# A change to a kernel

A Trainium2 kernel in raw Bass. Each change is traced through the code before it is run; then its result is given, and at the end why.

## The inputs

From the reference program:

~~~python
D_MODEL = 1024
BATCH = 1
SEQ = 2048
DEPTH = 1
DEC_BATCH = 8
DEC_SEQ = 4
PAST_LEN = 2048
PAGE_SIZE = 128
W_GROUP = D_MODEL // 4
D_MIX = 4 * W_GROUP
N_HEADS = 4
HEAD_DIM = W_GROUP // N_HEADS
N_IN_COLS = 9 * W_GROUP
CONV_A = 4
CONV_B = 3
RGLRU_C = 8.0
POOL_WINDOWS = (2, 4, 8, 16)
POOL_BUF = max(POOL_WINDOWS) - 1
POOL_GROUP = W_GROUP // len(POOL_WINDOWS)
D_FF = 4 * D_MODEL
Q_BLOCK = 128
SB_BIAS_INIT = -7.0
ALPHA = (2.0 * DEPTH) ** 0.25
BETA = (8.0 * DEPTH) ** -0.25
LN_EPS = 1e-5
kernel_name = "hybrid_parallel_heads_decode_step"
~~~

The reference program's inputs, by name, type and shape:

~~~text
x_prompt: float32 [1, 2048, 1024]
x_sample: float32 [8, 4, 1024]
cache_k: float32 [1, 160, 128, 4, 64]
cache_v: float32 [1, 160, 128, 4, 64]
state_rglru_h: float32 [1, 8, 256]
state_conv_a: float32 [1, 8, 3, 256]
state_conv_b: float32 [1, 8, 2, 256]
state_pool: float32 [1, 8, 15, 256]
page_table: int32 [8, 16]
ln_in_g: float32 [1024]
ln_in_b: float32 [1024]
w_in: float32 [1, 1024, 2304]
conv_a_w: float32 [1, 4, 256]
conv_a_b: float32 [1, 256]
lru_wa: float32 [1, 4, 64, 64]
lru_ba: float32 [1, 256]
lru_wx: float32 [1, 4, 64, 64]
lru_bx: float32 [1, 256]
lru_lambda: float32 [1, 256]
conv_b_w: float32 [1, 3, 256]
sb_bias: float32 [1, 4]
pool_w: float32 [1, 4, 64, 64]
pool_scale: float32 [1, 256]
w_out: float32 [1, 1024, 1024]
ln1_g: float32 [1, 1024]
ln1_b: float32 [1, 1024]
w_ff1: float32 [1, 1024, 4096]
w_ff2: float32 [1, 4096, 1024]
ln2_g: float32 [1, 1024]
ln2_b: float32 [1, 1024]
~~~

## The kernel

This version passes the check below. Parts that the changes do not touch are left out, as marked.

~~~python
from contextlib import ExitStack, contextmanager
import numpy as np
import concourse.bass as bass
from concourse import mybir
F32 = mybir.dt.float32
F32R = mybir.dt.float32r
I32 = mybir.dt.int32
ACT = mybir.ActivationFunctionType
ALU = mybir.AluOpType
P = 128
D = 1024
KT = D // P
SEQ = 2048
DECB, DECT = 8, 4
SMP = DECB * DECT
TOK = SEQ + SMP
# ... lines 17 to 19 left out
NR = BLK // ROW
# ... lines 21 to 35 left out
HD = 64
NH = 4
PAGE = 128
NPG = 16
PAST = NPG * PAGE
RING = 4
# ... lines 42 to 44 left out
CHW = 512
# ... lines 46 to 50 left out
X_AT = 0
# ... lines 52 to 54 left out
BUFA, BUFB, BUFP = 3, 2, 15
WINDOWS = (2, 4, 8, 16)
XA, GA, XB, GB, GC, Q, K, V, XP = range(9)
ORDER = [(g, c) for g in (XA, GA, XB, GC, GB, XP, K, V, Q) for c in (0, 1)]
AT = {gc: n for n, gc in enumerate(ORDER)}
# ... lines 60 to 95 left out
def tile_at(n):
    kind, b, q, i = step_at(n)
# ... lines 98 to 109 left out
PRE = KT + 2
N_STEPS = PRE + NB * STEPS_B - KT
CH = SEQ // CHW
SETS = [(c, h, a) for c in range(CH) for h in range(NH) for a in range(c, -1, -1)]
N_SETS, N_UNITS = len(SETS), 4 * len(SETS)
FIRST = [SETS.index((c, h, c)) for c in range(CH) for h in range(NH)]
# ... lines 116 to 122 stand in the diff
        SLOT_AT[base_of(_b) + 8 + _j] = ALONE + sum(SHARE[:_b]) + _j
ROWS2 = (1, 2, 4, 6)
# ... lines 125 to 148 left out
B_IN = [16 * (3 * (n + 1) + (n + 1) // NB) for n in range(2 * NB)]
D_IN = [16 * (n // 2 + 1 + 2 * len([m for m in range(n % 2, n + 1, 2) if m % NB == NB - 1])) for n in range(2 * NB)]
# ... lines 151 to 157 stand in the diff
    return p if p < GRP else SLOT_OF.get(p, p % 2)
def last_p_step(p):
# ... lines 160 to 162 left out
def p_taus(j, half):
    tau = 2 * (j - 78) + half
    return [tau] if 0 <= tau < ALONE else []
V_AT_STEP = {78: 0, 81: 1, 83: 2}
# ... lines 167 to 174 stand in the diff
        return (N_P + N_STEPS - 3 + m) % 3
    return last_bank(0, m - 1) if m else 3
def unit(t):
    v, i = divmod(t, 4)
    c, h, a = SETS[v]
    return v, i, CHW if a < c else (i + 1) * P, a == c
def build(nc, x_all, w_all, pvec, lnp, rows2, gates_a, gates_x, poolw, sbh, sbr, masks, ident_d, ck, cv, ptab,
          st_h, st_a, st_b, st_p, y_out, kv_out, so_out):
    ctx = ExitStack()
    with ctx:
        def sb(name, shape, dt=F32, stack=ctx):
            return stack.enter_context(nc.sbuf_tensor(name, shape, dt))
        def sb_at(name, shape, dt, mod, stack=ctx):
            short = (mod - (nc.sbuf_base + 31) // 32 * 32) % LINES
            if short:
                sb(f"before_{name}", [P, short // 4], F32, stack)
            return sb(name, shape, dt, stack)
        def sem(name):
# ... lines 193 to 200 stand in the diff
        whl = [sb_at(f"w_hi_lo_{n}", [P, WT], F32R, W_AT[n]) for n in range(2)]
        pv = sb("pv", [P, 2, NPV])
        ln_gb = sb("ln_gb", [P, 4, KT])
        mask = sb("mask", [P, DECT + 32])
        hs = sb("hs", [P, 2, DECB])
        bias_h = sb("bias_h", [P, NH + 1])
        nbias_h = sb("nbias_h", [P, NH + 1])
# ... lines 208 to 266 left out
        with ExitStack() as e:
# ... lines 268 to 274 left out
            ptb = sb("ptb", [1, DECB * NPG], I32, e)
# ... lines 276 to 295 stand in the diff
            with ExitStack() as e4:
                wsp = sb("wT_sample", [P, NPG, DECB, 16], F32, e4)
                yrow = sb("y_rows", [P, 2, 2 * P], F32, e4)
                wnw = sb("w_new", [SMP, DECB, 16], F32, e4)
                ycs = sb("ycs", [P, 2, SMP], F32, e4)
# ... lines 301 to 306 left out
            ytm = sb("y_low_part", [HD, CHW], F32, e)
            ych = sb("y_head", [HD, CHW], F32, e)
            with ExitStack() as e3:
                nat3 = sb("nat3", [P, NR, D], F32, e3)
            with ExitStack() as e3:
                pg = sb("pages", [P, RING, 4 * 2 * P], F32, e3)
# ... lines 313 to 358 left out
        s_pt = sem("page_table_in")
# ... lines 360 to 365 stand in the diff
        s_used, s_vused = sem("k_pages_used"), sem("v_pages_used")
        s_zd, s_sns = sem("z_new_done"), sem("sn_sample_made")
        s_sscan, s_ws, s_wsT, s_wsc = sem("sample_scan"), sem("w_sample_made"), sem("w_sample_transposed"), sem("wT_sample_copied")
        s_yzero, s_vac, s_yrow, s_ysel = sem("y_rows_zeroed"), sem("y_sample_summed"), sem("y_rows_copied"), sem("y_rows_paired")
# ... lines 370 to 380 stand in the diff
        s_yh, s_yl = sem("y_hi_made"), sem("y_lo_made")
# ... lines 382 to 385 left out
        s_row, s_out, s_so = sem("row_scaled"), sem("y_stored"), sem("state_stored")
# ... lines 387 to 394 left out
        def place_free(eng, other, b, k):
            i = k // 2
            if b == NB - 1 and k < 2:
                for n in (2, 3):
                    eng.wait_ge(s_t1st[n], 16 * (NB - 1))
            if b == NB - 1 and i >= 2:
                eng.wait_ge(s_t1st[i - 2], 16 * NB)
                eng.wait_ge(other, b * KT + k - 3)
            elif b:
                eng.wait_ge(s_t1st[i], 16 * b)
                eng.wait_ge(other, (b - 1) * KT + k + 1)
# ... lines 406 to 425 stand in the diff
                self.eng, self.sem, self.base, self.n = eng, sem, 0, 0
            def up(self, ins):
                ins.then_inc(self.sem, 1)
                self.n += 1
            def sync(self):
                wait_apart(self.eng, self.sem, self.base + self.n)
# ... lines 432 to 444 left out
        def _(sp):
# ... lines 446 to 519 left out
            def load_q(w):
                c, h = divmod(w, NH)
                stored(Q, h // 2, c)
                rows = proj_d[AT[Q, h // 2], HD * (h % 2):HD * (h % 2) + HD, c * CHW:(c + 1) * CHW]
                if w:
                    sp.wait_ge(s_qlo, w)
                for half in range(2):
                    sp.dma_start(qst[HD * half:HD * half + HD, :], rows).then_inc(s_qin, 16)
            def load_k(v):
                c, h, a = SETS[v]
                stored(K, h // 2, a)
                rows = kv_out[h // 2, HD * (h % 2):HD * (h % 2) + HD, a * CHW:(a + 1) * CHW]
                if v:
                    sp.wait_ge(s_klo, v)
                for half in range(2):
                    sp.dma_start(kst[HD * half:HD * half + HD, :], rows).then_inc(s_kin2, 16)
            def load_v_rows(m):
# ... lines 537 to 557 stand in the diff
                if tau + 3 in V_AT_SLOT:
                    load_v_rows(V_AT_SLOT[tau + 3])
# ... lines 560 to 565 left out
                if tau % 4 == 3 and (tau - 7) // 4 in FINAL:
                    w = FINAL.index((tau - 7) // 4)
                    c, h = divmod(w, NH)
                    sp.wait_ge(s_yc, w + 1)
                    sp.dma_start(y_d[4 + h // 2, HD * (h % 2):HD * (h % 2) + HD, c * CHW:(c + 1) * CHW], ych[:, :]).then_inc(s_yc_st, 16)
            def cols(b):
# ... lines 572 to 576 left out
            def load_y(b):
# ... lines 578 to 581 left out
                if b == NB - 1:
                    sp.wait_ge(s_vused, SUNITS - 32)
                for k in (0, 6):
                    w = 4 if k == 0 else 2
                    sp.dma_start(yin[:, k:k + w, :], y_d[k:k + w, :, cols(b)].rearrange("k p t -> p k t")).then_inc(s_yin, 16)
            def load_y_attention(b):
# ... lines 588 to 590 left out
                sp.dma_start(yin[:, 4:6, :], y_d[4:6, :, cols(b)].rearrange("k p t -> p k t")).then_inc(s_yin2, 16)
            def store_row(b, j):
                sp.wait_ge(s_row, b * NR + j + 1)
# ... lines 594 to 610 stand in the diff
                    load_k(1)
# ... lines 612 to 636 left out
            sp.dma_start(ptb[:, :], ptab).then_inc(s_pt, 16)
            sp.dma_start(gb2[:, :, :], rows2).then_inc(s_gb, 16)
            for n in range(N_STEPS):
# ... lines 640 to 650 stand in the diff
                    sp.dma_start(kv_out[2 + i, :, (NB - 1) * BLK:], stage[:, i, :]).then_inc(s_late, 16)
                if n + 4 < N_STEPS:
# ... lines 653 to 658 stand in the diff
                    store_row(b - 1, ROWS2.index(r - 1))
                if b < NB - 1:
                    if r == (20 if b < 3 else 28):
# ... lines 662 to 668 stand in the diff
                        sample_inputs()
                    if r == 51:
                        sp.wait_ge(s_yse, 4)
                        for c in range(2):
                            sp.dma_start(y_d[4 + c, :, SEQ:TOK], ycs[:, c, :]).then_inc(s_yst, 16)
            for j in range(NR):
                for half in range(2):
                    at = (NB - 1) * BLK + j * ROW
                    sp.wait_ge(s_row2, 2 * j + half + 1)
                    for first, last in ROW_PARTS:
                        sp.dma_start(y_out[at + first:at + last, half * 512:half * 512 + 512],
                                     nat3[first:last, j, half * 512:half * 512 + 512]).then_inc(s_out, 16)
            sp.wait_ge(s_out, 16 * NR * (NB - 1) + 64 * NR)
        @block.tensor
        def _(pe):
# ... lines 684 to 693 left out
            def project(j, amid=(), turned=()):
# ... lines 695 to 699 left out
                for k in range(KT):
# ... lines 701 to 708 stand in the diff
                            turn_back(1, d)
# ... lines 710 to 752 left out
            def scores(t):
                v, i, w, top = unit(t)
# ... lines 755 to 758 left out
                if t:
# ... lines 760 to 830 stand in the diff
                if k >= 2:
                    pe.wait_ge(s_wsc, k - 1)
                if k == 0:
                    pe.transpose(PS[0:SMP, 5, 0:P], sS[:, PAST:PAST + SMP], ident[:, :])
                for j in range(4):
                    t = 4 * (3 - k) + j
                    ins = pe.transpose(PS[:, 4 + 2 * (k % 2), j * P:(j + 1) * P], sS[:, t * P:(t + 1) * P], ident[:, :])
                ins.then_inc(s_wsT, 1)
# ... lines 839 to 845 stand in the diff
                for g in range(4):
                    ins = pe.matmul(out[g], wsp[:, page, 2 * g + four, :], pg[:, u % RING, g * 2 * P:(g + 1) * 2 * P],
                                    start=(page == 0), stop=False)
                ins.then_inc(s_vused, 1)
                if page == NPG - 1:
                    for g in range(4):
                        ins = pe.matmul(out[g], wnw[:, 2 * g + four, :], vnw[:, :], start=False, stop=True)
                    ins.then_inc(s_vac, 1)
# ... lines 854 to 859 left out
            def sample(r, half):
# ... lines 861 to 863 left out
                if half == 1 and (r - K_AT) % 2 == 0 and 0 <= n < 8:
# ... lines 865 to 873 stand in the diff
                kind, b, q, i = step_at(n)
                if kind == "up":
                    pe.wait_ge(s_r, b * FT + q * KT + i + 1)
                elif kind == "down":
# ... lines 878 to 882 left out
            def dense(n, groups=range(KT)):
                kind, b, q, i = step_at(n)
# ... lines 885 to 1029 left out
        def _(act):
# ... lines 1031 to 1106 left out
            def d_act(n):
# ... lines 1108 to 1110 left out
                act.activation(d6[:, :], PS[:, 5, 0:BLK], ACT.Copy, bias=0.0, scale=pv[:, n // NB, PSC:PSC + 1]).then_inc(s_dev, 1)
            def round_q(w):
                act.wait_ge(s_qin, 32 * (w + 1))
                if w >= 2:
                    act.wait_ge(s_z, 4 * FIRST[w - 1])
                act.activation(qs[:, w % 2, :], qst[:, :], ACT.Copy).then_inc(s_qhi, 1)
            def round_k(v):
                act.wait_ge(s_kin2, 32 * (v + 1))
# ... lines 1119 to 1127 stand in the diff
                act.wait_ge(s_z, t + 1)
# ... lines 1129 to 1164 stand in the diff
                if n >= N_STEPS:
                    return
# ... lines 1167 to 1169 left out
                act.activation(halves(w_hi(n)), raw_halves(n), ACT.Copy).then_inc(s_wh, 1)
            def hidden(n):
                kind, b, q, i = step_at(n)
# ... lines 1173 to 1209 left out
            def norm1_square(b, o):
                act.wait_ge(s_del, KT * (b - 1) + o)
                act.activation(lspr[:, :] if o == 1 else lsq[:, :], ldev[:, :], ACT.Square,
                               scale=(o / (o + 1.0) if o < KT else KT) ** 0.5).then_inc(s_sq, 1)
# ... lines 1214 to 1227 left out
            def norm1_back(ks):
                for k in ks:
                    if k % 2 == 0:
                        act.wait_ge(s_bt, NB * KT + k + 1)
                        act.activation(xr[:, k, :], PS[:, 4 + k % 4, 0:BLK], ACT.Identity, bias=ln_gb[:, 3, k:k + 1],
                                       scale=ln_gb[:, 2, k:k + 1]).then_inc(s_xfa, 1)
# ... lines 1234 to 1236 left out
                    act.activation(ah[:, k, :], xr[:, k, :], ACT.Copy).then_inc(s_xh, 1)
            def norm2_std(b, j):
                row_std(NR * (b + 1) + j)
# ... lines 1240 to 1253 stand in the diff
                    act.activation(wnw[:, :, :].rearrange("p b r -> p (b r)"), PS[0:SMP, 5, 0:P], ACT.Copy)
                t = 4 * (3 - k)
                act.activation(wsp[:, t:t + 4, :, :].rearrange("p j b r -> p (j b r)"), PS[:, 4 + 2 * (k % 2), :], ACT.Copy).then_inc(s_wsc, 1)
            def sample_rows(b):
                four, g = divmod(b, 4)
                rows = slice(32 * g, 32 * g + 16)
                act.wait_ge(s_vac, four + 1)
                act.wait_ge(s_yzero, 1)
                act.activation(yrow[rows, four, :], PS[rows, 3 + 3 * four, 0:2 * P], ACT.Copy).then_inc(s_yrow, 1)
            def sample(r):
                if r == K_AT - 1:
                    act.wait_ge(s_vnt, 1)
                    act.activation(vnw[:, :], PS[0:SMP, 7, 256:256 + 2 * P], ACT.Copy).then_inc(s_vnw, 1)
                if r == K_AT:
                    sample_sigmoids(-1)
                if r - K_AT >= 5 and (r - K_AT - 5) % 4 == 0 and (r - K_AT - 5) // 4 < 4:
                    sample_sigmoids((r - K_AT - 5) // 4)
                if 0 <= r - (K_AT + 19) < 4:
                    sample_w_copy(r - (K_AT + 19))
                if r - V_AT in (8, 16):
                    for b in range((r - V_AT - 8) // 2, (r - V_AT) // 2):
                        sample_rows(b)
            for j in range((NB - 1) * GRP, N_P):
# ... lines 1277 to 1283 left out
                if j == FIN_AT + 7:
                    round_q(0)
                    round_k(0)
# ... lines 1287 to 1294 stand in the diff
                if j in SPLIT:
                    split_hi(SPLIT[j])
# ... lines 1297 to 1355 left out
        def _(dve):
# ... lines 1357 to 1520 left out
            def d_mix(n):
# ... lines 1522 to 1529 left out
                def wider(dst, src, half, rows):
# ... lines 1531 to 1533 left out
                    if b == NB - 1:
                        d_, s_ = ext_at(dst, BUFP)[rows], ext_at(src, BUFP)[rows]
# ... lines 1536 to 1562 left out
            def round_q(w):
                dve.wait_ge(s_qhi, w + 1)
                dve.tensor_tensor(qs[HD:P, w % 2, :], qst[HD:P, :], qs[HD:P, w % 2, :].bitcast(F32), ALU.subtract).then_inc(s_qlo, 1)
# ... lines 1566 to 1575 stand in the diff
                dve.wait_ge(s_car, t + 1)
                if top:
                    dve.wait_ge(s_masked, 2 * TOPS.index(t) + 2)
                n_t = nP[:, t % 5, :]
                dve.tensor_tensor_scan(rev(n_t[:, 0:w]), rev(n_t[:, 0:w]), rev(n_t[:, 0:w]), n_t[:, w:w + 1], ALU.mult,
                                       ALU.bypass).then_inc(s_scan2, 1)
            def mult(t):
# ... lines 1583 to 1610 stand in the diff
                if n >= N_STEPS:
                    return
                dve.wait_ge(s_wh, n + (NC_IN + 1))
                dve.tensor_tensor(halves(w_lo(n)), raw_halves(n), halves(w_hi(n)).bitcast(F32), ALU.subtract).then_inc(s_wl, 1)
            def result(n):
                kind, b, q, o = step_at(n)
# ... lines 1617 to 1632 left out
            def hidden_lo(n):
                kind, b, q, i = step_at(n)
# ... lines 1635 to 1762 left out
            def norm1_back(ks):
# ... lines 1764 to 1768 left out
                for k in ks:
                    dve.wait_ge(s_xh, NB * KT + k + 1)
                    dve.tensor_tensor(al[:, k, :], xr[:, k, :], ah[:, k, :].bitcast(F32), ALU.subtract).then_inc(s_xl, 1)
            def norm2_row(b, j):
# ... lines 1773 to 1779 left out
                op(dve.scalar_tensor_tensor(out=row, in0=PS[0:ROW, bank:bank + 2, :].rearrange("p a b -> p (a b)"),
                                            scalar=mv[0:ROW, j, 0:1], in1=gb2[0:ROW, 0, :], op0=ALU.subtract, op1=ALU.mult))
                dve.scalar_tensor_tensor(out=row, in0=row, scalar=rstd[0:ROW, j:j + 1], in1=gb2[0:ROW, 1, :], op0=ALU.mult,
# ... lines 1783 to 1804 stand in the diff
                if k == 0:
                    new = slice(PAST, PAST + SMP)
# ... lines 1807 to 1814 left out
                dve.tensor_tensor(sS[:, first:last], sS[:, first:last], nS[:, first + 1:last + 1], ALU.mult).then_inc(s_ws, 1)
            def sample_result():
                dve.wait_ge(s_ysel, 2)
                for h in range(NH):
                    rows = slice(HD * (h % 2), HD * (h % 2) + HD)
                    src = PS[rows, 5, 64 * (h // 2):64 * (h // 2) + DECB * 8].rearrange("p (b s) -> p b s", s=8)
                    src = src[:, :, DECT * (h % 2):DECT * (h % 2) + DECT]
# ... lines 1822 to 1832 left out
            for j in range(NB * GRP + 1, N_P):
# ... lines 1834 to 1846 left out
                if j == FIN_AT + 7:
                    round_q(0)
# ... lines 1849 to 1855 stand in the diff
                        attention(tau)
# ... lines 1857 to 1924 left out
        def _(pool):
# ... lines 1926 to 2005 left out
            for t in range(N_UNITS):
                v, i, w, top = unit(t)
                if t >= 5:
                    pool.wait_ge(s_w, t - 4)
                if top:
                    pool.memset(nP[:, t % 5, w:w + 1], 1.0).then_inc(s_car, 1)
                    pool.wait_ge(s_sn, t + 1)
# ... lines 2013 to 2015 left out
                else:
                    pool.wait_ge(s_scan2, t - 3)
                    pool.tensor_copy(nP[:, t % 5, w:w + 1], nP[:, (t - 4) % 5, 0:1]).then_inc(s_car, 1)
            pool.wait_ge(s_av, N_SETS)
            pool.memset(qw[:, :, :, :], 0.0).then_inc(s_qzero, 1)
# ... lines 2021 to 2031 stand in the diff
def _channels(a):
    a = np.moveaxis(a, -1, 0)
    return np.ascontiguousarray(a.reshape((2, P) + a.shape[1:]))
# ... lines 2035 to 2091 left out
~~~

## The check

Each version is built for the chip and then run in the instruction-level simulator with its race detector on. The run must end, and the outputs must be finite and agree with the reference within bounds. A version can fail by a data race, a semaphore race, a deadlock, NaN or inf, wrong values, a read of memory that it has not written, or a refusal by the build. The simulator fills memory that was never written with NaN and refuses most reads of bytes that still belong to an earlier tile.

## Change 1, to the kernel above

~~~diff
--- before.py
+++ after.py
@@ -116,7 +116,7 @@
 FINAL = [SETS.index((c, h, 0)) for c in range(CH) for h in range(NH)]
 ALONE = 20
 SLOTS = N_UNITS + 4
-SHARE = (50, 50, SLOTS - ALONE - 100)
+SHARE = (46, 52, SLOTS - ALONE - 98)
 SLOT_AT = {}
 for _b, _n in enumerate(SHARE):
     for _j in range(_n):
@@ -151,7 +151,8 @@
 LASTW = SEQ - (NB - 1) * BLK
 SUNITS = 2 * 4 * DECB
 KB = 6
-FB = D // 4 // 32
+PGN = DECB * NPG
+GATHER_AT = {PRE + 1 + (3 * n) // 2: n for n in range(PGN)}
 K_AT, V_AT = 10, 33
 Y_AT = N_P - 5
 def p_slot(p):
@@ -167,8 +168,6 @@
 V_AT_SLOT = {24: 3, 40: 4, 60: 5, 80: 6, 110: 7}
 def v_made(h, a):
     return 2 * a + h // 2
-def v_tiles_done(tau):
-    return len(V_AT_STEP) + len([t for t in V_AT_SLOT if t < tau])
 TOPS = [t for t in range(N_UNITS) if SETS[t // 4][0] == SETS[t // 4][2]]
 def last_bank(half, m):
     if half == 0:
@@ -193,8 +192,9 @@
             return ctx.enter_context(nc.semaphore(name))
         proj_d = nc.dram_tensor("proj_scratch", (NC_IN, P, TOK), F32, kind="Internal").ap()
         x1_d = nc.dram_tensor("x1_scratch", (KT, P, TOK), F32, kind="Internal").ap()
-        vt_d = nc.dram_tensor("v_scratch", (CH, 2, P, 2, 4 * P), F32, kind="Internal").ap()
+        vt_d = nc.dram_tensor("v_scratch", (CH, NH, 32, CHW // 32, HD), F32, kind="Internal").ap()
         y_d = nc.dram_tensor("mixed_scratch", (KT, P, TOK), F32, kind="Internal").ap()
+        kd = nc.dram_tensor("k_gathered", (4 * DECB, P, 4, 4, HD), F32, kind="Internal").ap()
         PS = ctx.enter_context(nc.psum_tensor("PS", [P, 8, 512], F32))
         ident = sb("ident", [P, P])
         raw = sb("w_raw", [P, 2, KT * P])
@@ -276,20 +276,19 @@
             sb("behind_ptb", [P, 2 * BLK - P], F32, e)
             with ExitStack() as e4:
                 khl = sb("k_hi_lo", [P, 2, 2, CHW], F32R, e4)
-                vmk = sb("v_made", [P, 2, 4, P], F32R, e4)
-                vhl = sb("v_hi_lo", [P, 4, P], F32R, e4)
+                vmk = sb("v_made", [P, 2, CHW], F32, e4)
+                vq = sb("v_quarters", [P, CHW // 32, HD], F32, e4)
                 qs = sb("q_hi_lo", [P, 2, CHW], F32R, e4)
                 nP = sb("n_prompt", [P, 5, CHW + 1], F32, e4)
                 sP = sb("s_prompt", [P, 3, CHW], F32, e4)
-                wth = sb_at("wT_hi", [P, 4, CHW], F32R, X_AT, e4)
-                wtl = sb("wT_lo", [P, 4, CHW], F32R, e4)
+                wt = sb("w_turned", [P, 2, 4, CHW // 32, 32], F32, e4)
             with ExitStack() as e4:
-                kt = sb("k_pages_turned", [P, KB, 4, FB, 32], F32, e4)
+                kt = sb("k_pages_turned", [P, KB, 4 * 4, 2, 32], F32, e4)
                 sS = sb("s_sample", [P, PAST + SMP], F32, e4)
                 nS = sb("n_sample", [P, PAST + SMP + 1], F32, e4)
-                qw = sb("q_windows", [P, DECB, FB, 32], F32, e4)
-                q4 = sb("q_sample", [P, FB, SMP], F32, e4)
-                kn = sb("k_new", [32, FB, SMP], F32, e4)
+                qw = sb("q_windows", [P, DECB, 2, 32], F32, e4)
+                q4 = sb("q_sample", [P, 2, SMP], F32, e4)
+                kn = sb("k_new", [P, 2, SMP], F32, e4)
                 vnc = sb("v_new_channels", [P, 2, SMP], F32, e4)
                 vnw = sb("v_new", [SMP, 2 * P], F32, e4)
                 sel = sb("row_pairs", [P, 2, 4, 8], F32, e4)
@@ -360,6 +359,7 @@
         s_kqs = sem("sample_qkv_in")
         s_qzero = sem("q_windows_zeroed")
         s_qw = sem("q_windows_made")
+        s_kg = [sem(f"k_pages_gathered{n}") for n in range(4)]
         s_vnt, s_vnw = sem("v_new_transposed"), sem("v_new_copied")
         s_pg = [sem(f"pages_in{n}") for n in range(RING)]
         s_ktr = sem("k_pages_turned")
@@ -370,11 +370,11 @@
         s_yse, s_yst = sem("yc_sample_made"), sem("yc_stored")
         s_qin, s_qhi, s_qlo = sem("q_in"), sem("q_hi_made"), sem("q_lo_made")
         s_kin2, s_khi, s_klo = sem("k_in"), sem("k_hi_made"), sem("k_lo_made")
-        s_vin2, s_vtr, s_vhi, s_vlo = sem("v_in"), sem("v_transposed"), sem("v_hi_made"), sem("v_lo_made")
+        s_vin2, s_vtr = sem("v_in"), sem("v_turned")
         s_vts, s_vin3 = sem("v_tile_stored"), sem("v_tile_in")
         s_z, s_sn, s_car, s_scan2, s_w = sem("z_done"), sem("sn_made"), sem("carry_set"), sem("scan_made"), sem("w_made")
         s_masked = sem("diagonal_masked")
-        s_tr, s_wth, s_wtl, s_av = sem("w_transposed"), sem("wT_hi_made"), sem("wT_lo_made"), sem("av_done")
+        s_wt, s_av = sem("w_turned"), sem("av_done")
         s_ylow, s_yc, s_yc_st = sem("y_low_made"), sem("y_head_made"), sem("y_head_stored")
         s_yin, s_yin2, s_x1in = sem("y_in"), sem("y_attention_in"), sem("x1_in")
         s_afree = sem("a_pair_used")
@@ -406,20 +406,25 @@
         def wait_apart(eng, sem, value):
             eng.wait_ge(sem, value)
             eng.nop(nofuse=True)
-        def page_loads(eng, u):
-            m = u % 32
-            src = ck if u < 32 else cv
-            if u < 32:
-                at = [m % DECB * NPG + m // DECB * 4 + g for g in range(4)]
+        def pages_in(u):
+            n = u // RING + 1
+            return 16 * n if u < 32 else 16 * (32 // RING) + 64 * (n - 32 // RING)
+        def k_load(eng, u):
+            if u % 8 == 0:
+                eng.wait_ge(s_kg[u // 8], 16 * 4 * 4 * DECB)
+            if u >= RING:
+                eng.wait_ge(s_ktr, u - RING + 1)
+            eng.dma_start(pg[:, u % RING, :], kd[u].rearrange("p g a f -> p (g a f)")).then_inc(s_pg[u % RING], 16)
+        def v_loads(eng, u):
+            m = u - 32
+            at = [(m // NPG * 4 + g) * NPG + m % NPG for g in range(4)]
+            ids = [eng.value_load(ptb[0:1, n:n + 1], min_val=0, max_val=cv.shape[0] - 1) for n in at]
+            if m >= RING:
+                eng.wait_ge(s_vused, m - RING + 1)
             else:
-                at = [(m // NPG * 4 + g) * NPG + m % NPG for g in range(4)]
-            ids = [eng.value_load(ptb[0:1, n:n + 1], min_val=0, max_val=cv.shape[0] - 1) for n in at]
-            if u >= 32 + RING:
-                eng.wait_ge(s_vused, u - RING - 31)
-            elif u >= RING:
                 eng.wait_ge(s_ktr, u - RING + 1)
             for g, page in enumerate(ids):
-                eng.dma_start(pg[:, u % RING, g * 2 * P:(g + 1) * 2 * P], src[bass.ds(page, 1)].rearrange("o p n -> p (o n)")).then_inc(
+                eng.dma_start(pg[:, u % RING, g * 2 * P:(g + 1) * 2 * P], cv[bass.ds(page, 1)].rearrange("o p n -> p (o n)")).then_inc(
                     s_pg[u % RING], 16)
         class Tally:
             def __init__(self, eng, sem):
@@ -537,21 +542,23 @@
                 a, pair = divmod(m, 2)
                 stored(V, pair, a)
                 if m:
-                    sp.wait_ge(s_vts, 16 * m)
+                    sp.wait_ge(s_vtr, m)
                 if a == CH - 1:
                     sp.wait_ge(s_late, 32)
-                rows = vmk[:, 0, :, :].rearrange("p j c -> p (j c)").bitcast(F32)
-                sp.dma_start(rows, kv_out[2 + pair, :, a * CHW:(a + 1) * CHW]).then_inc(s_vin2, 16)
+                sp.dma_start(vmk[:, 0, :], kv_out[2 + pair, :, a * CHW:(a + 1) * CHW]).then_inc(s_vin2, 16)
             def store_v_tile(m):
-                sp.wait_ge(s_vlo, m + 1)
-                tile = vmk[:, :, :, :].rearrange("p h j c -> p (h j c)").bitcast(F32)
-                sp.dma_start(vt_d[m // 2, m % 2].rearrange("p h c -> p (h c)"), tile).then_inc(s_vts, 16)
+                a, pair = divmod(m, 2)
+                sp.wait_ge(s_vtr, m + 1)
+                for r in range(4):
+                    dst = vt_d[a, 2 * pair + r // 2, :, :, 32 * (r % 2):32 * (r % 2) + 32]
+                    sp.dma_start(dst, vmk[32 * r:32 * r + 32, 1, :].rearrange("p (k d) -> p k d", d=32)).then_inc(s_vts, 16)
             def load_v(v):
                 c, h, a = SETS[v]
-                sp.wait_ge(s_vts, 16 * (v_made(h, a) + 1))
+                sp.wait_ge(s_vts, 64 * (v_made(h, a) + 1))
                 if v:
                     sp.wait_ge(s_av, v)
-                sp.dma_start(vhl[:, :, :].rearrange("p j c -> p (j c)").bitcast(F32), vt_d[a, h // 2, :, h % 2]).then_inc(s_vin3, 16)
+                for quarter in range(4):
+                    sp.dma_start(vq[32 * quarter:32 * quarter + 32, :, :], vt_d[a, h]).then_inc(s_vin3, 16)
             def attention(tau):
                 if tau - 1 in V_AT_SLOT:
                     store_v_tile(V_AT_SLOT[tau - 1])
@@ -594,17 +601,18 @@
                 sp.dma_start(y_out[b * BLK + j * ROW:b * BLK + (j + 1) * ROW], nat3[0:ROW, j, :]).then_inc(s_out, 16)
             def sample_inputs():
                 sp.wait_ge(s_yc_st, 16 * CH * NH)
-                sp.wait_ge(s_pt, 16)
-                def blocks(two):
-                    return two[:, :, SEQ:TOK].rearrange("c (i d) t -> d (c i) t", d=32)
+                for h in range(NH):
+                    for dst, two in ((q4, proj_d[AT[Q, 0]:AT[Q, 0] + 2]), (kn, kv_out[0:2])):
+                        rows = two[h // 2, HD * (h % 2):HD * (h % 2) + HD, SEQ:TOK].rearrange("(c d) t -> d c t", d=32)
+                        sp.dma_start(dst[32 * h:32 * h + 32, :, :], rows).then_inc(s_kqs, 16)
+                sp.dma_start(vnc[:, :, :], kv_out[2:4, :, SEQ:TOK].rearrange("c p t -> p c t")).then_inc(s_kqs, 16)
+            def gather_k(n):
+                b, page = divmod(n, NPG)
+                u, g = DECB * (page // 4) + b, page % 4
+                at = sp.value_load(ptb[0:1, n:n + 1], min_val=0, max_val=ck.shape[0] - 1)
                 for a in range(4):
-                    sp.dma_start(q4[32 * a:32 * a + 32, :, :], blocks(proj_d[AT[Q, 0]:AT[Q, 0] + 2])).then_inc(s_kqs, 16)
-                sp.dma_start(kn[:, :, :], blocks(kv_out[0:2])).then_inc(s_kqs, 16)
-                sp.dma_start(vnc[:, :, :], kv_out[2:4, :, SEQ:TOK].rearrange("c p t -> p c t")).then_inc(s_kqs, 16)
-            def sample_pages(u):
-                if u == 0:
-                    sp.wait_ge(s_out, 16 * NR * 3)
-                page_loads(sp, u)
+                    src = ck[bass.ds(at, 1), 32 * a:32 * a + 32, :].rearrange("o k (h f) -> h (o k) f", f=HD)
+                    sp.dma_start(kd[u, :, g, a, :].rearrange("(h k) f -> h k f", k=32), src).then_inc(s_kg[page // 4], 16)
             for j in range((NB - 1) * GRP, N_P):
                 if j == FIN_AT + 7:
                     load_q(1)
@@ -640,11 +648,15 @@
                 b, r = divmod(n - PRE, STEPS_B)
                 if b == 3:
                     if r == 9:
-                        for u in range(0, RING, 2):
-                            sample_pages(u)
-                    for u in range(RING, SUNITS, 2):
+                        sp.wait_ge(s_out, 16 * NR * 3)
+                        for u in range(RING):
+                            k_load(sp, u)
+                    for u in range(RING, SUNITS):
                         if r == (K_AT + (u - RING) // 2 if u < 32 + RING else V_AT + (u - 36) // 2):
-                            sample_pages(u)
+                            if u < 32:
+                                k_load(sp, u)
+                            elif u % 2 == 0:
+                                v_loads(sp, u)
                 if n - KT in (2, 3):
                     i = n - KT - 2
                     sp.wait_ge(s_lev, i + 1)
@@ -653,6 +665,10 @@
                     load_weights(n + 4)
                 if n in SLOT_AT:
                     attention(SLOT_AT[n])
+                if n in GATHER_AT:
+                    if GATHER_AT[n] == 0:
+                        sp.wait_ge(s_pt, 16)
+                    gather_k(GATHER_AT[n])
                 if n < PRE:
                     continue
                 if b >= 1 and r - 1 in ROWS2:
@@ -662,7 +678,7 @@
                         load_x1(b + 1)
                     if r == (40 if b < 3 else 50):
                         load_y(b + 1)
-                    if r == 52:
+                    if r == 54:
                         load_y_attention(b + 1)
                 if b == 3:
                     if r == 0:
@@ -701,8 +717,6 @@
                     if p == 0:
                         pe.wait_ge(s_xl, b * KT + k + 1)
                     if k == KT // 2:
-                        if j in V_AT_STEP:
-                            turn_v(V_AT_STEP[j])
                         for tau in amid:
                             attention(tau)
                         for d in turned:
@@ -760,71 +774,51 @@
                     pe.wait_ge(s_sn, t)
                 c, h, a = SETS[v]
                 q = qs[:, (c * NH + h) % 2, i * P:(i + 1) * P]
-                pe.matmul(PS[:, 6, 0:w], q, khl[:, v % 2, 0, 0:w], start=True, stop=False)
-                pe.matmul(PS[:, 6, 0:w], q, khl[:, v % 2, 1, 0:w], start=False, stop=True).then_inc(s_z, 1)
-            def turn(t):
-                v, i, w, top = unit(t)
-                pe.wait_ge(s_w, t + 1)
-                if t >= 2:
-                    pe.wait_ge(s_wtl, t - 1)
-                for j in range(w // P):
-                    ins = pe.transpose(PS[:, 5 + 2 * (t % 2), j * P:(j + 1) * P], sP[:, t % 3, j * P:(j + 1) * P], ident[:, :])
-                ins.then_inc(s_tr, 1)
-            def turn_v(m):
-                pe.wait_ge(s_vin2, 16 * (m + 1))
-                if m:
-                    pe.wait_ge(s_vlo, m)
-                for j in range(4):
-                    ins = pe.transpose(PS[:, 4, j * P:(j + 1) * P], vmk[:, 0, j, :].bitcast(F32), ident[:, :])
-                ins.then_inc(s_vtr, 1)
+                pe.matmul(PS[:, 7, 0:w], q, khl[:, v % 2, 0, 0:w], start=True, stop=False)
+                pe.matmul(PS[:, 7, 0:w], q, khl[:, v % 2, 1, 0:w], start=False, stop=True).then_inc(s_z, 1)
             def weigh(v):
                 c, h, a = SETS[v]
-                pe.wait_ge(s_vin3, 16 * (v + 1))
-                pe.wait_ge(s_wtl, 4 * v + 4)
+                pe.wait_ge(s_vin3, 64 * (v + 1))
+                pe.wait_ge(s_wt, 4 * v + 4)
                 if v in FIRST and v:
                     pe.wait_ge(s_yc, FIRST.index(v))
-                for j in range(4):
-                    first = j * P if a == c else 0
-                    pe.matmul(PS[:, 3, first:CHW], vhl[:, j, :], wth[:, j, first:CHW], start=(a == c and j == 0), stop=False)
-                    ins = pe.matmul(PS[:, 3, first:CHW], vhl[:, j, :], wtl[:, j, first:CHW], start=False, stop=(a == 0 and j == 3))
+                for k in range(0, CHW // 32, 2):
+                    first = k // 4 if a == c else 0
+                    for quarter in range(4):
+                        rows = slice(32 * quarter, 32 * quarter + 32)
+                        for side in range(2):
+                            ins = pe.matmul(PS[HD * side:HD * side + HD, 3 + quarter, first * 32:P], vq[rows, k + side, :],
+                                            wt[rows, v % 2, first:4, k + side, :], start=(a == c and k == 0),
+                                            stop=(a == 0 and k == CHW // 32 - 2))
                 ins.then_inc(s_av, 1)
             def attention(tau):
                 if tau < N_UNITS:
                     scores(tau)
-                if 2 <= tau < N_UNITS + 2:
-                    turn(tau - 2)
-                if tau in V_AT_SLOT:
-                    turn_v(V_AT_SLOT[tau])
                 if tau % 4 == 2 and 0 <= (tau - 6) // 4 < N_SETS:
                     weigh((tau - 6) // 4)
             def attention_paused(done):
                 pe.wait_ge(s_sn, min(done, N_UNITS))
-                pe.wait_ge(s_wtl, min(done - 2, N_UNITS))
-                pe.wait_ge(s_vlo, v_tiles_done(done))
+                pe.wait_ge(s_yc, len([v for v in FINAL if 4 * v + 7 < done]))
             def sample_new():
-                pe.wait_ge(s_kqs, 96)
+                pe.wait_ge(s_kqs, 144)
                 pe.wait_ge(s_yc, CH * NH)
                 for hp in range(2):
                     ins = pe.transpose(PS[0:SMP, 7, 256 + hp * P:256 + (hp + 1) * P], vnc[:, hp, :], ident[:, :])
                 ins.then_inc(s_vnt, 1)
                 pe.wait_ge(s_qw, NH * 2)
                 for f in range(2):
-                    for i in range(FB):
+                    for c in range(2):
                         for j in range(4):
-                            ins = pe.matmul(PS[32 * j:32 * j + 32, 3, 0:SMP], qw[0:32, 4 * f + j, i, :], kn[:, i, :],
-                                            start=(f == 0 and i == 0), stop=(f == 1 and i == FB - 1))
+                            ins = pe.matmul(PS[32 * j:32 * j + 32, 7, 0:SMP], qw[:, 4 * f + j, c, :], kn[:, c, :],
+                                            start=(f == 0 and c == 0), stop=(f == 1 and c == 1))
                 ins.then_inc(s_zd, 1)
             def sample_scores(n):
                 q, f = divmod(n, 2)
                 pe.wait_ge(s_ktr, 4 * n + 4)
-                if f == 0:
-                    pe.wait_ge(s_sns, q + 1)
-                for i in range(FB):
-                    for a in range(4):
-                        rows = slice(32 * a, 32 * a + 32)
-                        for j in range(4):
-                            ins = pe.matmul(PS[32 * j:32 * j + 32, 3 + a, q * P:(q + 1) * P], qw[rows, 4 * f + j, i, :],
-                                            kt[rows, (4 * n + j) % KB, :, i, :], start=(f == 0 and i == 0), stop=(f == 1 and i == FB - 1))
+                for c in range(2):
+                    for j in range(4):
+                        ins = pe.matmul(PS[32 * j:32 * j + 32, 3 + q, :], qw[:, 4 * f + j, c, :], kt[:, (4 * n + j) % KB, :, c, :],
+                                        start=(f == 0 and c == 0), stop=(f == 1 and c == 1))
                 ins.then_inc(s_used, 1)
             def sample_w_turn(k):
                 pe.wait_ge(s_ws, k + 1)
@@ -839,7 +833,7 @@
             def sample_values(m):
                 four, page = divmod(m, NPG)
                 u = 32 + m
-                pe.wait_ge(s_pg[u % RING], 64 * (u // RING + 1))
+                pe.wait_ge(s_pg[u % RING], pages_in(u))
                 if m == 0:
                     pe.wait_ge(s_wsc, 4)
                 out = [PS[32 * g:32 * g + 16, 3 + 3 * four, 0:2 * P] for g in range(4)]
@@ -865,9 +859,9 @@
                     sample_scores(n)
                 if half == 0 and 0 <= r - (K_AT + 19) < 4:
                     sample_w_turn(r - (K_AT + 19))
-                m = 2 * (r - V_AT) + half
-                if 0 <= m < 32:
-                    sample_values(m)
+                if half == 1 and 0 <= r - V_AT < 16:
+                    sample_values(2 * (r - V_AT))
+                    sample_values(2 * (r - V_AT) + 1)
                 if half == 1 and r - V_AT in (9, 17):
                     sample_pairs((r - V_AT - 9) // 8)
             def free_bank(n):
@@ -1119,9 +1113,6 @@
                 if v >= 2:
                     act.wait_ge(s_z, 4 * (v - 1))
                 act.activation(khl[:, v % 2, 0, :], kst[:, :], ACT.Copy).then_inc(s_khi, 1)
-            def round_v(m):
-                act.wait_ge(s_vtr, m + 1)
-                act.activation(vmk[:, :, :, 0:HD], PS[:, 4, :].rearrange("p (j h d) -> p h j d", h=2, d=HD), ACT.Copy).then_inc(s_vhi, 1)
             def sigmoids(t):
                 v, i, w, top = unit(t)
                 c, h, a = SETS[v]
@@ -1129,36 +1120,24 @@
                 if t == 0:
                     act.wait_ge(s_pst, P_AT[NC_IN - 1, 1] + 1)
                 if t >= 3:
-                    act.wait_ge(s_tr, t - 2)
-                act.activation(sP[:, t % 3, 0:w], PS[:, 6, 0:w], ACT.Sigmoid, scale=HD ** -0.5, bias=bias_h[:, h:h + 1])
+                    act.wait_ge(s_wt, t - 2)
+                act.activation(sP[:, t % 3, 0:w], PS[:, 7, 0:w], ACT.Sigmoid, scale=HD ** -0.5, bias=bias_h[:, h:h + 1])
                 if t >= 5:
                     act.wait_ge(s_w, t - 4)
                     act.wait_ge(s_car, t)
-                act.activation(nP[:, t % 5, 0:w], PS[:, 6, 0:w], ACT.Sigmoid, scale=-HD ** -0.5, bias=nbias_h[:, h:h + 1]).then_inc(s_sn, 1)
-            def round_w(t):
-                v, i, w, top = unit(t)
-                act.wait_ge(s_tr, t + 1)
-                if i == 0 and v:
-                    act.wait_ge(s_av, v)
-                nj = w // P
-                act.activation(wth[:, 0:nj, i * P:(i + 1) * P], PS[:, 5 + 2 * (t % 2), 0:w].rearrange("p (j q) -> p j q", q=P),
-                               ACT.Copy).then_inc(s_wth, 1)
+                act.activation(nP[:, t % 5, 0:w], PS[:, 7, 0:w], ACT.Sigmoid, scale=-HD ** -0.5, bias=nbias_h[:, h:h + 1]).then_inc(s_sn, 1)
             def low_part(w):
                 act.wait_ge(s_av, FINAL[w] + 1)
                 if w:
                     act.wait_ge(s_yc, w)
-                act.activation(ytm[:, :], PS[HD:P, 3, :], ACT.Copy).then_inc(s_ylow, 1)
+                act.activation(ytm[:, :].rearrange("p (i a q) -> p a i q", a=4, q=32), PS[HD:P, 3:7, 0:P].rearrange("p a (i q) -> p a i q", q=32), ACT.Copy).then_inc(s_ylow, 1)
             def attention(tau):
-                if 2 <= tau < N_UNITS + 2:
-                    round_w(tau - 2)
                 if tau < N_UNITS:
                     sigmoids(tau)
                 if tau % 4 == 1 and (tau + 3) // 4 in FIRST:
                     round_q(FIRST.index((tau + 3) // 4))
                 if tau % 4 == 2 and (tau + 2) // 4 < N_SETS:
                     round_k((tau + 2) // 4)
-                if tau in V_AT_SLOT:
-                    round_v(V_AT_SLOT[tau])
                 if tau % 4 == 2 and (tau - 6) // 4 in FINAL:
                     low_part(FINAL.index((tau - 6) // 4))
             def hi_ahead(n):
@@ -1240,14 +1219,12 @@
             def sample_sigmoids(c):
                 if c < 0:
                     act.wait_ge(s_zd, 1)
-                    z = PS[:, 3, 0:SMP]
-                    s_, n_ = sS[:, PAST:PAST + SMP], nS[:, PAST:PAST + SMP]
+                    cols, z = slice(PAST, PAST + SMP), PS[:, 7, 0:SMP]
                 else:
                     act.wait_ge(s_used, 2 * c + 2)
-                    z = PS[:, 3:7, c * P:(c + 1) * P].rearrange("p a (g k) -> p a g k", k=32)
-                    s_, n_ = (t[:, c * CHW:(c + 1) * CHW].rearrange("p (g a k) -> p a g k", g=4, k=32) for t in (sS, nS))
-                act.activation(s_, z, ACT.Sigmoid, bias=bias_h[:, NH:NH + 1], scale=HD ** -0.5)
-                act.activation(n_, z, ACT.Sigmoid, bias=nbias_h[:, NH:NH + 1], scale=-HD ** -0.5).then_inc(s_sns, 1)
+                    cols, z = slice(c * CHW, (c + 1) * CHW), PS[:, 3 + c, :]
+                act.activation(sS[:, cols], z, ACT.Sigmoid, bias=bias_h[:, NH:NH + 1], scale=HD ** -0.5)
+                act.activation(nS[:, cols], z, ACT.Sigmoid, bias=nbias_h[:, NH:NH + 1], scale=-HD ** -0.5).then_inc(s_sns, 1)
             def sample_w_copy(k):
                 act.wait_ge(s_wsT, k + 1)
                 if k == 0:
@@ -1287,8 +1264,6 @@
                     act.activation(std[0:ROW, :], ident[0:ROW, 0:NR], ACT.Sigmoid).then_inc(s_root, 1)
                     wait_apart(act, s_root, 2)
                 for half in range(2):
-                    if half and j in V_AT_STEP:
-                        round_v(V_AT_STEP[j])
                     for tau in p_taus(j, half):
                         attention(tau)
                 put_out(j)
@@ -1566,10 +1541,11 @@
             def round_k(v):
                 dve.wait_ge(s_khi, v + 1)
                 dve.tensor_tensor(khl[:, v % 2, 1, :], kst[:, :], khl[:, v % 2, 0, :].bitcast(F32), ALU.subtract).then_inc(s_klo, 1)
-            def round_v(m):
-                dve.wait_ge(s_vhi, m + 1)
-                dve.tensor_tensor(vmk[:, :, :, HD:P], PS[:, 4, :].rearrange("p (j h d) -> p h j d", h=2, d=HD),
-                                  vmk[:, :, :, 0:HD].bitcast(F32), ALU.subtract).then_inc(s_vlo, 1)
+            def turn_v(m):
+                dve.wait_ge(s_vin2, 16 * (m + 1))
+                if m:
+                    dve.wait_ge(s_vts, 64 * m)
+                dve.transpose(vmk[:, 1, :], vmk[:, 0, :]).then_inc(s_vtr, 1)
             def scan(t):
                 v, i, w, top = unit(t)
                 dve.wait_ge(s_sn, t + 1)
@@ -1583,28 +1559,29 @@
                 v, i, w, top = unit(t)
                 dve.wait_ge(s_scan2, t + 1)
                 dve.tensor_tensor(sP[:, t % 3, 0:w], sP[:, t % 3, 0:w], nP[:, t % 5, 1:w + 1], ALU.mult).then_inc(s_w, 1)
-            def round_w(t):
+            def turn(t):
                 v, i, w, top = unit(t)
-                dve.wait_ge(s_wth, t + 1)
-                nj = w // P
-                dve.tensor_tensor(wtl[:, 0:nj, i * P:(i + 1) * P], PS[:, 5 + 2 * (t % 2), 0:w].rearrange("p (j q) -> p j q", q=P),
-                                  wth[:, 0:nj, i * P:(i + 1) * P].bitcast(F32), ALU.subtract).then_inc(s_wtl, 1)
+                dve.wait_ge(s_w, t + 1)
+                if i == 0 and v >= 2:
+                    dve.wait_ge(s_av, v - 1)
+                dve.transpose(wt[:, v % 2, i, 0:w // 32, :].rearrange("p k q -> p (k q)"), sP[:, t % 3, 0:w]).then_inc(s_wt, 1)
             def head(w):
                 dve.wait_ge(s_ylow, w + 1)
                 if w:
                     dve.wait_ge(s_yc_st, 16 * w)
-                dve.tensor_tensor(ych[:, :], ytm[:, :], PS[0:HD, 3, :], ALU.add).then_inc(s_yc, 1)
+                dve.tensor_tensor(*(t.rearrange("p (i a q) -> p a i q", a=4, q=32) for t in (ych[:, :], ytm[:, :])),
+                                  PS[0:HD, 3:7, 0:P].rearrange("p a (i q) -> p a i q", q=32), ALU.add).then_inc(s_yc, 1)
             def attention(tau):
                 if 1 <= tau < N_UNITS + 1:
                     mult(tau - 1)
                 if 2 <= tau < N_UNITS + 2:
-                    round_w(tau - 2)
+                    turn(tau - 2)
                 if tau % 4 == 1 and (tau + 3) // 4 in FIRST:
                     round_q(FIRST.index((tau + 3) // 4))
                 if tau % 4 == 2 and (tau + 2) // 4 < N_SETS:
                     round_k((tau + 2) // 4)
                 if tau in V_AT_SLOT:
-                    round_v(V_AT_SLOT[tau])
+                    turn_v(V_AT_SLOT[tau])
                 if tau % 4 == 3 and (tau - 7) // 4 in FINAL:
                     head(FINAL.index((tau - 7) // 4))
             def lo_ahead(n):
@@ -1783,22 +1760,23 @@
                                          op1=ALU.add).then_inc(s_row, 1)
             def sample_new(part):
                 if part == 0:
-                    dve.wait_ge(s_kqs, 96)
+                    dve.wait_ge(s_kqs, 144)
                 if part == 1:
                     dve.wait_ge(s_qzero, 1)
                     for f in range(2):
                         for h in range(NH):
-                            dst = qw[:, 4 * f:4 * f + 4, 2 * h:2 * h + 2, 16 * f + 4 * h:16 * f + 4 * h + DECT]
-                            src = q4[:, 2 * h:2 * h + 2, 16 * f:16 * f + 16].rearrange("p i (b t) -> p b i t", t=DECT)
+                            rows = slice(32 * h, 32 * h + 32)
+                            dst = qw[rows, 4 * f:4 * f + 4, :, 16 * f + 4 * h:16 * f + 4 * h + DECT]
+                            src = q4[rows, :, 16 * f:16 * f + 16].rearrange("p c (b t) -> p b c t", t=DECT)
                             dve.tensor_copy(dst, src).then_inc(s_qw, 1)
                 if part == 2:
                     ones = ident[:, :].rearrange("p (b h q s) -> p h q b s", b=4, h=2, q=2)
                     own.up(dve.tensor_copy(sel[:, :, :, :], ones[:, 0]))
             def turn_pages(u):
-                dve.wait_ge(s_pg[u % RING], 64 * (u // RING + 1))
+                dve.wait_ge(s_pg[u % RING], pages_in(u))
                 if u >= KB:
                     dve.wait_ge(s_used, (u - KB) // 4 + 1)
-                dve.transpose(kt[:, u % KB, :, :, :].rearrange("p g i k -> p (g i k)"), pg[:, u % RING, :]).then_inc(s_ktr, 1)
+                dve.transpose(kt[:, u % KB, :, :, :].rearrange("p g c k -> p (g c k)"), pg[:, u % RING, :]).then_inc(s_ktr, 1)
             def sample_scan(k):
                 dve.wait_ge(s_sns, 5)
                 first, last = (3 - k) * CHW, (4 - k) * CHW if k else PAST + SMP
@@ -1849,7 +1827,7 @@
                     round_k(0)
                 for half in range(2):
                     if half and j in V_AT_STEP:
-                        round_v(V_AT_STEP[j])
+                        turn_v(V_AT_STEP[j])
                     for tau in p_taus(j, half):
                         if tau:
                             scan(tau - 1)
@@ -2021,11 +1999,10 @@
             pool.wait_ge(s_pt, 16)
             pool.wait_ge(s_out, 16 * NR * 3)
             pool.wait_ge(s_yl, 16)
-            for u in range(1, SUNITS, 2):
-                if u == 37:
-                    pool.wait_ge(s_ws, 4)
-                    pool.memset(yrow[:, :, :], 0.0).then_inc(s_yzero, 1)
-                page_loads(pool, u)
+            pool.wait_ge(s_ws, 4)
+            pool.memset(yrow[:, :, :], 0.0).then_inc(s_yzero, 1)
+            for u in range(33, SUNITS, 2):
+                v_loads(pool, u)
 def _tiles(w, rows, cols):
     a = w.reshape(rows, KT, P, cols, P)
     return a.transpose(3, 0, 2, 1, 4).reshape(cols * rows, P, KT * P)
~~~

### Trace

1. Hunks in order.
   - `SHARE` becomes (46, 52, `SLOTS - ALONE - 98`); `GATHER_AT` is new; `v_tiles_done` is removed.
   - DRAM: `vt_d` is reshaped and `kd` is new.
   - SBUF: `vmk`, `vq` and `wt` replace `vhl`, `wth` and `wtl`; `kt`, `qw`, `q4` and `kn` get new shapes.
   - Semaphores: `s_kg` (four) and `s_wt` are new; `s_vhi`, `s_vlo`, `s_tr`, `s_wth` and `s_wtl` go.
   - SP: `k_load`, `v_loads`, `gather_k`, V tile store and load, `sample_inputs`, and the timing of `load_y_attention`.
   - PE: scores move from bank 6 to 7; `turn` and `turn_v` go; `weigh` writes banks 3 to 6; `sample_new` scores move from bank 3 to 7; `sample_scores` takes bank `3+q` and drops its `s_sns` wait; values go two per step.
   - ACT: `round_v` and `round_w` go; the sigmoids read bank 7 or `3+c`.
   - DVE: `turn` and `turn_v` are block transposes; `head` reads four banks.
   - Pool: the `yrow` memset comes earlier, and Pool loads odd V pages only.

2. Pauses. There are 40 sets, 160 units and 164 slots. The accumulators now hold banks 3 to 6, and `norm1_back` reads `PS[:, 4 + k % 4, ...]`. Can a pause leave a sum open there? The cuts are 20, 66, 118 and 164. `weigh(v)` runs at tau 4v+6. Before 20 the last is v=3; before 66 it is v=14 (tau 62); before 118 it is v=27 (tau 114). FINAL is 0-3, 5, 7, 9, 11, 14, 17, 20, 23, 27, 31, 35, 39, so each cut ends a head. `attention_paused` waits for the matching `s_yc` count and for `s_sn`. Closed.

3. Weights turned. `dve.transpose` puts sP[32a+q, 32k+kk] at `wt[32a+kk, v%2, i, k, q]`. `vq` repeats the same V rows in each quarter, so bank 3+a gets query i*128+32a+q, and `low_part` and `head` unscramble with `(i a q)`. On a diagonal set `first = k // 4`; unit i has 4(i+1) blocks, so every block read was written. The start at k=0 spans all 128 columns. The row tiles go to four different banks, which the Trainium skill's PSUM page requires of row tiles running together; the two sides lie in different quadrants.

4. Reuse of `wt`, `sP` and `vq`. `turn` for v≥2 waits `s_av >= v - 1`, so set v-2 has been read. ACT at t waits `s_wt >= t - 2`, so unit t-3 has been turned. `load_v` waits `s_av >= v`. Four DMAs give 64 per set, and `weigh` waits `64 * (v + 1)`. For t=8 (v=2, i=0) DVE waits `s_av >= 1`; `weigh(0)` is at PE tau 6 and this turn at DVE tau 10. No cycle.

5. V tiles. `turn_v` puts channel 32r+d, key 32k+kk at row 32r+kk; the store sends r to head 2*pair+r//2, columns 32(r%2). `load_v_rows(m)` waits `s_vtr >= m`, `turn_v(m)` waits `s_vts >= 64m`, and the loads wait `64 * (m+1)`. Tile m+1 is turned only after tile m's 64, so the count has one meaning. Closed.

6. K gather. Page n gives u = 8*(page//4)+b and g = page%4, with four DMAs. Each `s_kg` gets 4*8*4*16 = 2048, which is `16 * 4 * 4 * DECB`. `gather_k(0)` first waits `s_pt`. The source (h, 32, 64) matches the destination (h, k, f). After the turn, `kt[32h+d, g*4+a, c, k]` holds channel 32c+d of head h, the layout of `q4` and `kn`; `qw` is zero outside each head's columns, so K=128 sums one head per column.

7. `s_pg`. K pages add 16 and V pages 64. `pages_in(31)` = 128 and `pages_in(32)` = 192. Pool's u=33 waits `s_ktr >= 30`, so page 29 was consumed first. SP's u=36 at r=33 waits `s_vused >= 1`; PE computes m=0 and 1 at r=33, with weights already loaded ahead. Pool waits for `s_ws` 4 before u=33; that needs only scores. No deadlock.

8. Space. The prompt stack is 8192+4096+4096+4096+10260+6144+16384 = 53268 bytes. The old sample stack was 24576+8320+8324+8192+1024+1024+256+1024+256 = 52996. The common maximum grows by about 0.3 KiB before alignment, and the old `sb_at` padding goes. The total cannot be formed; the growth is small. `qw` now falls inside `wt`; its memset waits `s_av >= N_SETS`. Closed.

9. `sample_scores` without `s_sns`. K page group q has bank 3+q to itself, and earlier readers of banks 3 to 6 are covered by `pe.wait_ge(s_yc, CH * NH)`. `sample_w_turn` enters banks 4 to 6 after `s_ws`, which follows `s_sns >= 5`. Closed.

10. `sample_new` on PE, whole in the print. Two transposes write `PS[0:SMP, 7, 256:512]` and raise `s_vnt`. Then comes `pe.wait_ge(s_qw, NH * 2)`, then `ins = pe.matmul(PS[32 * j:32 * j + 32, 7, 0:SMP], ...)`. On ACT, `act.wait_ge(s_vnt, 1)` is followed by a copy reading `PS[0:SMP, 7, 256:256 + 2 * P]`. Both are bank 7, and for j=0 the same partitions 0 to 31. Does anything make PE wait for that copy? The copy raises `s_vnw`; the printed PE code between transposes and matmuls waits only on `s_qw`. `s_qw` comes from DVE copies whose printed waits are `s_kqs` and `s_qzero`, neither of which follows the ACT copy. The placement of those DVE calls is left out, but no printed line ties them to `s_vnw`.

11. Before the change these matmuls went to bank 3, so the V copy in bank 7 had no PE neighbour. Now PE may write the bank right after the same transposes that release ACT. The columns differ (0:32 against 256:512), which does not help: the skill's PSUM page says a TensorE write and a ScalarE read of one bank and quadrant collide even at disjoint columns. The old `s_sns` wait separated just such same-bank, other-column accesses.

12. Weighing. Steps 2 to 9 close by named waits. Step 10 leaves an unordered PE write and ACT read of bank 7, quadrant 0, and the natural timing puts them together, since `s_qw` is likely satisfied early. The forecast is a PSUM bank conflict in `sample_new`, reported as a data race.

Verdict before the run: it fails with a data race (chance of passing: 14 in 100).

### Result

The version failed with a data race.

~~~text
PsumBankConflict: PSUM bank conflict (core 0): Activation READ(PS) and the earlier PE WRITE(PS) both use PSUM bank 7, partitions 0-31, and nothing orders them: the earlier instruction is PE instruction #11009 and engine Activation is only synchronized with PE instructions through #10996.
Prior Instruction I-18794 :  PE Matmult out=[dt.float32@PS_set+3584:[[4096, 32], [1, 32]]] in=[dt.float32@k_new_set+32:[[64, 128], [1, 32]], dt.float32@q_windows_set+288:[[512, 128], [1, 32]]] start_tensor_calc=False stop_tensor_calc=True tile_size=(128, 32) tile_position=(0, 0) 
Current Instruction I-26374 : ACT Activation wait:S[v_new_transposed]>=1 out=[dt.float32@v_new_set:[[256, 32], [1, 256]]] in=[dt.float32@PS_set+3840:[[4096, 32], [1, 256]], 0, 1, 0] func=ActivationFunctionType.Copy  update:S[v_new_copied]++1
~~~

## Trying a fix

Step 10 found this fault. The earlier PE WRITE, #11009, is the j=0, f=1, c=1 matmul of `sample_new` into columns 0 to 31; Activation's READ is the `vnw` copy, synchronized only through #10996, the last `s_vnt` transpose. Repair: transpose and copy V later, after `s_ws`, avoiding a mid-step wait that might deadlock.

~~~diff
--- before.py
+++ after.py
@@ -803,7 +803,4 @@
                 pe.wait_ge(s_kqs, 144)
                 pe.wait_ge(s_yc, CH * NH)
-                for hp in range(2):
-                    ins = pe.transpose(PS[0:SMP, 7, 256 + hp * P:256 + (hp + 1) * P], vnc[:, hp, :], ident[:, :])
-                ins.then_inc(s_vnt, 1)
                 pe.wait_ge(s_qw, NH * 2)
                 for f in range(2):
@@ -826,4 +823,7 @@
                     pe.wait_ge(s_wsc, k - 1)
                 if k == 0:
+                    for hp in range(2):
+                        ins = pe.transpose(PS[0:SMP, 7, 256 + hp * P:256 + (hp + 1) * P], vnc[:, hp, :], ident[:, :])
+                    ins.then_inc(s_vnt, 1)
                     pe.transpose(PS[0:SMP, 5, 0:P], sS[:, PAST:PAST + SMP], ident[:, :])
                 for j in range(4):
@@ -1229,4 +1229,6 @@
                 act.wait_ge(s_wsT, k + 1)
                 if k == 0:
+                    act.wait_ge(s_vnt, 1)
+                    act.activation(vnw[:, :], PS[0:SMP, 7, 256:256 + 2 * P], ACT.Copy).then_inc(s_vnw, 1)
                     act.activation(wnw[:, :, :].rearrange("p b r -> p (b r)"), PS[0:SMP, 5, 0:P], ACT.Copy)
                 t = 4 * (3 - k)
@@ -1239,7 +1241,4 @@
                 act.activation(yrow[rows, four, :], PS[rows, 3 + 3 * four, 0:2 * P], ACT.Copy).then_inc(s_yrow, 1)
             def sample(r):
-                if r == K_AT - 1:
-                    act.wait_ge(s_vnt, 1)
-                    act.activation(vnw[:, :], PS[0:SMP, 7, 256:256 + 2 * P], ACT.Copy).then_inc(s_vnw, 1)
                 if r == K_AT:
                     sample_sigmoids(-1)
~~~

Bank 7 now holds the new scores first. `s_ws` follows `s_sns >= 5`, so their read precedes the transposes, and the V copy precedes the `s_wsc` count that `sample_values` awaits. No count or space changes. The risks are a left-out early wait on `s_vnw`, which would deadlock, a left-out use of bank 7, and a second fault in the gathers, space or weighing that the first one hid. A pass is somewhat more likely than not. Chance of passing: 66 in 100.

The patched version stopped with an error in the simulator.

~~~text
RuntimeError: Attempt to update semaphore #165 pages_in1 in software dma but it must start at 0 and instead its value is 128
~~~

### A second try, on top of the first

The run gives no bank conflict any more; Pool's first V load comes behind its wait on `s_ws`, so the simulator is past the new scores, and a fault that the first one hid now shows. The message names `pages_in1`, that is `s_pg[1]`, at 128. `k_load` runs on SP for u = 1, 5, up to 29: eight hardware DMAs of 16 make 128. Then Pool's `v_loads` for u=33 raises the same semaphore from a software DMA, which must find it at 0. Slot 3 has the same fault with u=35. Before the change Pool loaded every odd page, so slots 1 and 3 had software DMAs only; moving all K loads to SP set it off. Pool's loads need semaphores of their own, counted from 0, in the increment and in the wait of PE. Even slots stay on SP throughout.

~~~diff
--- before.py
+++ after.py
@@ -363,4 +363,5 @@
         s_vnt, s_vnw = sem("v_new_transposed"), sem("v_new_copied")
         s_pg = [sem(f"pages_in{n}") for n in range(RING)]
+        s_pgv = [sem(f"v_pages_in{n}") for n in range(RING // 2)]
         s_ktr = sem("k_pages_turned")
         s_used, s_vused = sem("k_pages_used"), sem("v_pages_used")
@@ -407,6 +408,10 @@
             eng.wait_ge(sem, value)
             eng.nop(nofuse=True)
+        def page_sem(u):
+            return s_pgv[u % RING // 2] if u >= 32 and u % 2 else s_pg[u % RING]
         def pages_in(u):
             n = u // RING + 1
+            if u >= 32 and u % 2:
+                return 64 * (n - 32 // RING)
             return 16 * n if u < 32 else 16 * (32 // RING) + 64 * (n - 32 // RING)
         def k_load(eng, u):
@@ -426,5 +431,5 @@
             for g, page in enumerate(ids):
                 eng.dma_start(pg[:, u % RING, g * 2 * P:(g + 1) * 2 * P], cv[bass.ds(page, 1)].rearrange("o p n -> p (o n)")).then_inc(
-                    s_pg[u % RING], 16)
+                    page_sem(u), 16)
         class Tally:
             def __init__(self, eng, sem):
@@ -834,5 +839,5 @@
                 four, page = divmod(m, NPG)
                 u = 32 + m
-                pe.wait_ge(s_pg[u % RING], pages_in(u))
+                pe.wait_ge(page_sem(u), pages_in(u))
                 if m == 0:
                     pe.wait_ge(s_wsc, 4)
~~~

Pool's u=33 and u=35 now raise fresh semaphores from 0, four DMAs making 64, which `pages_in` returns. u=37 waits `s_vused >= 2`, after PE has seen the earlier 64, so each count keeps one meaning; K waits and even slots are unchanged. Two more semaphores must fit the supply. The V values, the late V copy and the final outputs may still hide a fault, but most of the changed path has already run, so a pass is likelier than not. Chance of passing: 76 in 100.

The patched version passed the check.

The run confirms both repairs together, in the simulator and not on a chip. The patch cures both faults: bank 7 holds V only after ACT has read the new scores, and Pool's V loads count from 0. It gives up the early place of the V transposes and copy, now beside the first weight turn, and takes two more semaphores. That a wait inside `sample_new` might deadlock rested on left-out code; a wait on `s_vnw` in front of the score matmuls would order the pair too, and was not run.

## Why change 1 failed

A TensorE write and a ScalarE read of one PSUM bank and quadrant need an order between them even at disjoint columns, by the Trainium skill's PSUM page. Before the change the score matmuls wrote bank 3, away from the V copy in bank 7. On a chip such a pair, if it meets in time, collides, and the reader mostly gets wrong data; whether the two overlap in time there was not run.

The second fault has its own rule: the simulator lets a software DMA raise a semaphore only if that semaphore starts at 0, and the Trainium skill's DMA page asks for one dedicated to DMA, at 0 at its first DMA use. Waiting until all earlier counts have arrived does not meet that rule, since the value stays above 0. Before the change `s_pg[1]` and `s_pg[3]` were raised only by Pool, and `s_pg[0]` and `s_pg[2]` only by SP.

The trace in hindsight. The forecast of the first failure was right, and step 10 decided it. The trace did not foresee the second: step 7 follows the counts of `s_pg` and the reuse of its slots, but never asks which kind of DMA raises each semaphore.

Step 12 is loose: "Steps 2 to 9 close by named waits" is false for step 3, which names no wait and closes on the block order, four banks and different quadrants, and for the space in step 8, which closes on a small growth although the total could not be formed. For step 7 the waits hold, but they do not close the second fault. The other numbers recount correctly, among them 53268 and 52996 bytes, 2048 per `s_kg`, and cuts 20, 66, 118.

"likely satisfied early" in step 12 is a guess about left-out DVE calls; the fault does not need it. Step 11's last sentence holds for q = 1 to 3 only: at q = 0 the old `s_sns` wait separated the read of the new scores in bank 3, columns 0 to 31, from matmuls into columns 0 to 127, which overlap them. Step 11's "no PE neighbour" rests partly on left-out dense code, and step 9's "earlier readers" is shown only for the attention's reads, since the banks that `norm2_row` reads are left out. Step 1 is loose in two places: `vmk` existed before and is reshaped, from F32R to F32, and the values already went two per step, one in each half, where now both go in the second half.

To carry over. When a change moves a matmul output into a PSUM bank, list every other engine's pending access to that bank and quadrant, whatever the columns, and find the wait that orders each; a semaphore that releases the reader does not hold back PE's next write. When it moves a DMA to another engine, check as well that each semaphore raised by a software DMA is at 0 at its first such use; here earlier hardware DMAs had raised it.
